# A change to a kernel

A Trainium2 kernel in raw Bass. Each change is traced through the code before it is run; then its result is given, and at the end why.

## The inputs

From the reference program:

~~~python
D_MODEL = 1024
BATCH = 1
SEQ = 512
DEPTH = 2
ATTN_HEAD_DIM = 64
ATTN_HEADS = D_MODEL // 128
ATTN_KV_HEADS = ATTN_HEADS // 4
ROPE_DIM = ATTN_HEAD_DIM // 4
ROPE_THETA = 500000.0
WINDOW = 128
ATTN_BLOCK = 128
MLSTM_HEAD_DIM = 128
MLSTM_HEADS = D_MODEL // 256
MLSTM_CHUNK = 64
CONV_WIDTH = 4
N_EXPERTS = 16
N_GROUPS = 4
EXPERTS_PER_GROUP = N_EXPERTS // N_GROUPS
TOP_K = 2
D_FF_EXPERT = D_MODEL // 2
MOE_BLOCK = 256
EPS = 1e-6
ATTN_Q_W = ATTN_HEADS * ATTN_HEAD_DIM
ATTN_KV_W = ATTN_KV_HEADS * ATTN_HEAD_DIM
MLSTM_W = MLSTM_HEADS * MLSTM_HEAD_DIM
IN_WIDTHS = (ATTN_Q_W, ATTN_KV_W, ATTN_KV_W, 2 * MLSTM_W, MLSTM_W, MLSTM_HEADS, MLSTM_HEADS, MLSTM_W, D_MODEL, D_MODEL)
D_IN = ATTN_Q_W + 2 * ATTN_KV_W + 4 * MLSTM_W + 2 * MLSTM_HEADS + 2 * D_MODEL
kernel_name = "hybrid_swa_mlstm_grouped_moe_trunk"
~~~

The reference program's inputs, by name, type and shape:

~~~text
x: float32 [1, 512, 1024]
c: float32 [1, 1024]
positions: int32 [1, 512]
ada_w: float32 [2, 1024, 6144]
ada_b: float32 [2, 6144]
norm_mix_w: float32 [2, 1024]
norm_ffn_w: float32 [2, 1024]
w_in: float32 [2, 1024, 4872]
b_igate: float32 [2, 4]
b_fgate: float32 [2, 4]
q_norm_w: float32 [2, 64]
k_norm_w: float32 [2, 64]
sinks: float32 [2, 8]
conv_w: float32 [2, 4, 1024]
conv_b: float32 [2, 1024]
mlstm_norm_w: float32 [2, 512]
w_attn_up: float32 [2, 512, 1024]
w_mlstm_up: float32 [2, 512, 1024]
w_out: float32 [2, 1024, 1024]
router_w: float32 [1024, 16]
router_bias: float32 [16]
w_gate: float32 [2, 16, 1024, 512]
w_up: float32 [2, 16, 1024, 512]
w_down: float32 [2, 16, 512, 1024]
~~~

## The kernel

This version passes the check below. Parts that the changes do not touch are left out, as marked.

~~~python
from contextlib import ExitStack
import numpy as np
import concourse.bass as bass
from concourse import mybir
ALU = mybir.AluOpType
ACT = mybir.ActivationFunctionType
F32 = mybir.dt.float32
BF16 = mybir.dt.bfloat16
I32 = mybir.dt.int32
U32 = mybir.dt.uint32
AX = mybir.AxisListType
P = 128
NEG = -1.0e30
THETA = 500000.0
EPS = 1e-6
MB = 64
# ... lines 17 to 30 stand in the diff
    o += [("gates", 0)]
    for m in range(8):
        o += [("mqk", m)]
        if m == 0:
# ... lines 35 to 54 stand in the diff
    o += [("rl", 0), ("lg", 0), ("rank", 0)]
    return {name: n for n, name in enumerate(o)}
def trunk(nc, x, c, positions, ada_w, ada_b, norm_mix_w, norm_ffn_w, w_in, b_igate, b_fgate,
          q_norm_w, k_norm_w, sinks, conv_w, conv_b, mlstm_norm_w, w_attn_up, w_mlstm_up, w_out,
          router_w, router_bias, w_gate, w_up, w_down, out):
    _, S, D = x.shape
    DEPTH = ada_w.shape[0]
    NT = S // P
    KD = D // P
# ... lines 64 to 68 left out
    HM = b_igate.shape[1]
# ... lines 70 to 84 left out
    with ExitStack() as ctx:
        def sb(name, shape, dt=F32):
            return ctx.enter_context(nc.sbuf_tensor(name, shape, dt))
        ring = sb("weight_ring", [P, RING, 4096])
        xs = sb("x_tokens", [P, NT, D])
        regA = sb("regA", [P, NT * D])
        hT = sb("h_features", [P, KD, S])
# ... lines 92 to 95 left out
        merged = sb("merged_features", [P, KD, S])
        xn = regA[:, :].rearrange("p (i d) -> p i d", i=NT)
        qk_rows = regA[:, 0:NT * 768].rearrange("p (i n) -> p i n", i=NT)
        attn_o = regA[:, 0:4 * S].rearrange("p (c t) -> p c t", c=4)
        rstack = regA[:, NT * 896:NT * 896 + S]
        v_rows = regA[:, NT * 768:NT * 768 + NT * P].rearrange("p (i n) -> p i n", i=NT)
# ... lines 102 to 112 left out
        crow = regP[0:KD, 1024 + P:1024 + 2 * P]
        rt = regP[:, 0:1024]
        mqkT = ring[:, 4, :].rearrange("p (m t) -> p m t", m=KD)
        prob = ring[:, 5, 0:2048].rearrange("p (b h n) -> p b h n", b=2, h=4)
        argm = ring[:, 5, 0:2048].rearrange("p (h t) -> p h t", h=HM)
        mo_t = ring[:, 5, 2048:4096].rearrange("p (i n) -> p i n", i=NT)
# ... lines 119 to 126 left out
        xT = mflat[:, 1024:1024 + KD * MB].rearrange("p (k r) -> p k r", k=KD)
# ... lines 128 to 130 left out
        yb = mflat[:, 3072:3584]
        zeros = vaug[:, :, :, :].rearrange("p a b c -> p (a b c)")[:, 0:D]
        rows4 = mflat[0:HM, D:D + 6 * S].rearrange("p (r t) -> p r t", r=6)
        yg = [hT[:, :, :].rearrange("p a b -> p (a b)").rearrange("p (i d) -> p i d", i=NT), xn]
        vflat = vaug[:, :, :, :].rearrange("p a b c -> p (a b c)")
        as8 = lambda ap: ap.rearrange("p (k n) -> p k n", k=KD)
        gate_w = [as8(ring[:, 1, :]), as8(ring[:, 3, :]), hT[:, :, :]]
        up_w = [as8(ring[:, 0, :]), as8(ring[:, 4, :]), as8(regA[:, :])]
        down_w = [[ring[:, 2, D * k:D * k + D] for k in range(FC)],
                  [regB[:, D * k:D * k + D] for k in range(FC - 1)] + [vflat[:, 0:D]],
                  [ring[:, 5, D * k:D * k + D] for k in range(FC)]]
        head_w = [as8(ring[:, 0, :]), as8(ring[:, 1, :]), as8(ring[:, 2, :]), hT[:, :, :]]
        ada_home = {"x": as8(xs[:, :, :].rearrange("p i d -> p (i d)")), "A": as8(regA[:, :])}
        mrow = regU[:, 0:1024].rearrange("p (b n) -> p b n", b=2)
        def sum_buf(n):
            buf = regU if n < N_HALVED else regP
            return buf[:, 512 * (n % 2):512 * (n % 2) + 512]
        ident = sb("ident", [P, P])
        ones = sb("ones", [P, P])
        onesb = sb("ones_bf16", [P, P], BF16)
        triu = sb("strictly_before_bf16", [P, P], BF16)
        mask = sb("window_mask", [P, 256])
        maskT = sb("causal_mask_T", [P, P])
        fold = sb("fold16", [P, E])
        cz = sb("c_padded", [P, KD, 32])
        rwz = sb("router_padded", [P, KD, 32])
# ... lines 157 to 166 left out
        A1 = sb("scale1", [P, KD])
        A2 = sb("scale2", [P, KD])
        wmc = sb("mlstm_norm_half", [P, HM])
        g1bc = sb("g1_rows", [P, D])
# ... lines 171 to 174 left out
        wgz = sb("gate_columns_padded", [P, KD, 32])
# ... lines 176 to 189 left out
        ps = [ctx.enter_context(nc.psum_tensor(f"bank{b}", [P, 512], F32)) for b in range(8)]
        pj = ps[0:2]
        att_s = [ps[2], ps[3]]
        att_t = [ps[4], ps[5]]
        mix_sems, moe_sems = [], []
        def lsem(name):
            s = ctx.enter_context(nc.semaphore(name))
            mix_sems.append(s)
            return s
# ... lines 199 to 202 left out
        def gsem(name):
            return ctx.enter_context(nc.semaphore(name))
# ... lines 205 to 209 left out
        head_in = [gsem(f"head_in{n}") for n in range(HEAD_ADA)]
# ... lines 211 to 213 left out
            "head_sq", "head_ask", "head_pow", "head_xn", "head_step"))
        yg_in = [[gsem(f"yg_in{k}_{i}") for i in range(NT)] for k in range(2)]
        w_dn = [gsem(f"w_down{p}") for p in range(BUF)]
        HELD = [len(range(p, E, BUF)) for p in range(BUF)]
        item_in = {n: lsem(f"{n}_in") for n in ("q", "kv", "mqk0", "mqk1", "mv", "mo", "ga0", "ga1", "ya", "yb",
# ... lines 219 to 225 stand in the diff
        pj_ready = lsem("pj_ready")
        pj_free = [lsem("pj_free0"), lsem("pj_free1")]
        dve_step, pow_ask, pow_done = (lsem(n) for n in ("dve_step", "pow_ask", "pow_done"))
        xn_ready, qk_ready, qk_sq = lsem("xn_ready"), lsem("qk_ready"), lsem("qk_sq")
        s_ready, s_read, m_ready, e_ready, p_norm, pt_ready, pt_evac, o_ready, o_evac = (lsem(n) for n in (
            "s_ready", "s_read", "m_ready", "e_ready", "p_norm", "pt_ready", "pt_evac", "o_ready", "o_evac"))
        rows_ready = lsem("rows_ready")
        gates_f, stack_zero = lsem("gates_f"), lsem("stack_zero")
        ma_ready, ma_act, w_ready, mb_ready, ic_ready, c_upd, hm_ready = (lsem(n) for n in (
            "ma_ready", "ma_act", "w_ready", "mb_ready", "ic_ready", "c_upd", "hm_ready"))
        tb_sum, merged_ready, x_upd, ffn_sq = (lsem(n) for n in ("tb_sum", "merged_ready", "x_upd", "ffn_sq"))
        conv_in, conv_z, conv_t = lsem("conv_in"), lsem("conv_z"), lsem("conv_t")
        routed, tables, combined = lsem("routed"), lsem("tables"), esem("combined")
# ... lines 239 to 248 left out
        SLOT = {"q": 3, "kv": 4, "mqk0": 5, "mqk1": 0, "mv": 1, "mo": 2, "ga0": 3, "ga1": 0, "ya": 1, "yb": 2,
                "gb0": 3, "gb1": 0, "wo0": 4, "wo1": 5}
        COLS = {"q": (AQ, 512), "kv": (AK, 256), "mqk0": (MQK, 512), "mqk1": (MQK + 512, 512), "mv": (MV, 512), "mo": (MO, 512),
                "ga0": (GA, 512), "ga1": (GA + 512, 512), "gb0": (GB, 512), "gb1": (GB + 512, 512)}
        def slot(name, k, w):
            return ring[:, SLOT[name], 0:k * w].rearrange("p (k n) -> p k n", k=k)
        def item(l, name):
# ... lines 256 to 261 left out
            return slot(name, 4, D), cols8({"ya": w_attn_up, "yb": w_mlstm_up}[name], l, 0, D)
# ... lines 263 to 266 left out
        def through(eng, name, i):
            eng.wait_ge(pj_ready, GI[(name, i)] + 1)
        def arrived(eng, name):
            eng.wait_ge(item_in[name], 16)
        def ready(eng, name, i=0):
            g = GI[(name, i)]
            eng.wait_ge(pj_ready, g + 1)
            return pj[g % 2], pj_free[g % 2]
        def h1_bank(i, half):
            return ps[4 + 2 * (i % 2) + half]
        def wait_reg(eng, sem, value):
            eng.wait_ge(sem, value)
            eng.sem_inc(passed, 1)
        def wait_head(eng, sem, t, each, k):
            if isinstance(t, int):
# ... lines 282 to 287 stand in the diff
            eng.wait_ge(ada_summed, n + 1)
        def start_layer(eng, l):
            if isinstance(l, int):
                eng.wait_ge(mix_cleared, l + 1)
            else:
# ... lines 293 to 298 left out
        def _(sp):
            def params(l):
# ... lines 301 to 308 left out
                rows(g1bc[:, :], lay(ada_b, l)[:, 2 * D:3 * D].to_broadcast([P, D]))
# ... lines 310 to 330 left out
            sp.dma_start(xs[:, :, :], x.rearrange("a (i p) d -> p (a i) d", p=P)).then_inc(x_in, 16)
            for j in range(1, HEAD_ADA):
# ... lines 333 to 336 left out
            with sp.Fori(0, DEPTH) as l:
                nxt = nc.s_assert_within(l + 1, 1, DEPTH - 1, skip_runtime_bounds_check_because="used where l < DEPTH - 1 only")
                def load_ada(n):
                    ahead, c_ = STREAM[n]
                    src = cols8(ada_w, DEPTH - 1 if ahead else l, 512 * c_, 512)
                    sp.dma_start(ada_home[ADA_SLOT[n]], src).then_inc(ada_in[ADA_SLOT[n]], 16)
# ... lines 343 to 345 left out
                sp.dma_start(xsave.rearrange("(i p) d -> p i d", p=P), xs[:, :, :]).then_inc(x_kept, 16)
                sp.wait_ge(head_sum, HEAD_ADA)
                for name in ("mqk0", "mqk1", "mv", "mo"):
                    load(l, name)
                wait_reg(sp, x_kept, l * 16 + 16)
                load_ada(0)
# ... lines 352 to 361 left out
                through(sp, "mqk", 7)
                load(l, "ga1")
                through(sp, "mv", NT - 1)
                load(l, "ya")
                through(sp, "mo", NT - 1)
                load(l, "yb")
                summed(sp, 0)
                load_ada(1)
                through(sp, "ga", 3)
                load(l, "gb0")
                summed(sp, 1)
                load_ada(2)
                summed(sp, 2)
                load_ada(3)
                through(sp, "ga", 7)
                load(l, "gb1")
                def load_gate(p, e):
                    sp.dma_start(gate_w[p], of(w_gate, l, e)).then_inc(w_gu[p], 16)
                def load_up(p, e):
                    sp.dma_start(up_w[p], of(w_up, l, e)).then_inc(w_gu[p], 16)
                def load_expert(p, e):
                    wait_reg(sp, gu_ready, blocks_through(sp, e - BUF))
                    load_gate(p, e)
                    load_up(p, e)
                through(sp, "ya", 7)
                load_ada(4)
                summed(sp, 3)
                load_ada(5)
                load_gate(0, 0)
                through(sp, "hmT", NT - 1)
                load(l, "wo0")
                for n in range(6, len(STREAM)):
                    summed(sp, n - 2)
                    load_ada(n)
                    if n == 7:
                        load(l, "wo1")
                    if n == 9:
                        through(sp, "gb", 3)
                        load_gate(1, 1)
                summed(sp, len(STREAM) - 1)
                sp.dma_start(xs[:, :, :], xsave.rearrange("(i p) d -> p i d", p=P)).then_inc(x_back, 16)
                through(sp, "gb", 7)
                load_up(0, 0)
                through(sp, "wo", 2 * NT - 1)
                load_up(1, 1)
                sp.wait_ge(pj_ready, GI[("rl", 0)] + 1)
                load_gate(2, 2)
                sp.wait_ge(xt_ready, 1)
                load_up(2, 2)
                with sp.If(l < DEPTH - 1):
                    sp.wait_ge(x_upd, NT)
# ... lines 413 to 428 left out
                with sp.If(l == DEPTH - 1):
                    for i in range(NT):
                        sp.wait_ge(combined, i + 1)
                        sp.dma_start(out[0, P * i:P * i + P, :], xs[:, i, :]).then_inc(out_done, 16)
            sp.wait_ge(out_done, 16 * NT)
        @block.gpsimd
        def _(pool):
# ... lines 436 to 448 left out
            po.memset(ones[:, :], 1.0)
# ... lines 450 to 481 left out
            with pool.Fori(0, DEPTH) as l:
# ... lines 483 to 489 left out
                for j in range(KD):
                    pool.wait_ge(tb_sum, j + 1)
                    po.tensor_tensor(merged[:, j, :], merged[:, j, :], tb[:, j % 2, :], ALU.add).then_inc(merged_ready, 1)
                def load_down(p, e):
                    if p != 1:
                        po.dma_start(ring[:, (2, 1, 5)[p], :].rearrange("p (k n) -> p k n", k=FC), of(w_down, l, e)).then_inc(w_dn[p], 16)
# ... lines 496 to 498 left out
                through(pool, "yb", 7)
# ... lines 500 to 532 left out
        def _(act):
# ... lines 534 to 538 left out
            ac.activation(cz[:, :, 0], ps[2][:, 0:KD], ACT.Silu).then_inc(act_const, 1)
            def square(t, i):
                ac.activation(head_squares, xs[:, i, :], ACT.Square, accum_out=ss[:, i:i + 1]).then_inc(head_sq, 1)
            def normalise(t, i):
                wait_head(act, head_pow, t, NT, i + 1)
                ac.activation(xn[:, i, :], xs[:, i, :], ACT.Copy, scale=rs[:, i:i + 1]).then_inc(head_xn, 1)
# ... lines 545 to 550 left out
            def head_rows(t):
                for j in range(HEAD_ADA):
                    wait_head(act, head_sum, t, HEAD_ADA, j + 1)
                    if j >= 2:
                        wait_head(act, head_bc, t, HEAD_ADA, j - 1)
# ... lines 556 to 569 left out
            with act.Fori(0, DEPTH) as l:
                for i in range(NT):
                    bank, free = ready(act, "q", i)
# ... lines 573 to 579 left out
                    bank, free = ready(act, "kv", i)
# ... lines 581 to 583 left out
                bank, free = ready(act, "gates")
                act.wait_ge(head_bc, HEAD_ADA)
# ... lines 586 to 588 left out
                def gates_act():
                    bank, free = ready(act, "gsum")
# ... lines 591 to 595 left out
                def conv_act(m):
                    bank, free = ready(act, "mqk", m)
# ... lines 598 to 609 left out
                def qkT_evac(i):
                    bank, free = ready(act, "qT", i)
                    ac.activation(qkT[:, 0:4, P * i:P * i + P], bank[:, :].rearrange("p (c t) -> p c t", c=4), ACT.Copy).then_inc(free, 1)
                    bank, free = ready(act, "kT", i)
# ... lines 614 to 629 left out
                def att_o(u):
                    n = u // HKV
                    act.wait_ge(o_ready, u // 2 + 1)
                    for g in range(HKV):
                        o4 = ps[6][64 * g:64 * g + 64, :].rearrange("p (a b t) -> p b a t", a=2, b=2)
# ... lines 635 to 637 left out
                for s in range(16):
# ... lines 639 to 642 left out
                    elif s < 12:
# ... lines 644 to 646 left out
                        bank, free = ready(act, "mv", i)
                        ac.activation(vaug[:, i, :, 0:DM], bank[:, :].rearrange("p (h n) -> p h n", h=HM), ACT.Copy).then_inc(free, 1)
                    else:
                        i = s - 12
                        bank, free = ready(act, "mo", i)
# ... lines 652 to 667 left out
                bank, free = ready(act, "rT")
# ... lines 669 to 672 left out
                def m_act_a(u):
# ... lines 674 to 678 left out
                    ac.activation(ke[:, u % 2, :], ps[b][:, 0:P], ACT.Copy, scale=colR[:, c_, 2, h:h + 1])
                    ac.activation(ex[:, u % 2, :], argm[:, h, P * c_:P * c_ + P], ACT.Exp, bias=colR[:, c_, 0, h:h + 1]).then_inc(ma_act, 1)
                def m_act_b(u):
                    c_, h = u // HM, u % HM
                    act.wait_ge(mb_ready, u + 1)
                    if c_ > 0:
                        if u >= HM + 2:
                            act.wait_ge(c_upd, u - 1)
                        ac.activation(icb[:, u % 2, :], ps[4 + u % 2][:, 256:256 + DM + 1], ACT.Copy,
# ... lines 688 to 690 left out
                for j in range(8):
                    bank, free = ready(act, "ga", j)
# ... lines 693 to 698 left out
                for j in range(8):
                    bank, free = ready(act, "gb", j)
# ... lines 701 to 703 left out
                for i in range(NT):
# ... lines 705 to 707 left out
                    ac.activation(squares, xs[:, i, :], ACT.Square, accum_out=ss[:, 4 + i:5 + i]).then_inc(ffn_sq, 1)
                for k in range(1, KD, 2):
                    bank, free = ready(act, "h2T", k)
                    ac.activation(hT[:, k, :], bank[:, :], ACT.Identity, scale=A2[:, k:k + 1],
                                  bias=modc[:, 24 + k:25 + k]).then_inc(free, 1)
                bank, free = ready(act, "rl")
                act.wait_ge(ffn_sq, NT)
                ac.activation(small[:, 0:512], bank[:, :], ACT.Copy).then_inc(free, 1)
                bank, free = ready(act, "lg")
# ... lines 717 to 721 left out
                def xt_act():
                    for k in range(0, KD, 2):
                        last = ac.activation(xT[:, k, :], ps[2][:, MB * k:MB * k + MB], ACT.Identity,
# ... lines 725 to 728 left out
                def silu_():
                    ac.activation(hsil[64:P, :], ps[3][0:64, :], ACT.Silu).then_inc(sil_ready, 1)
                def h_evac():
                    ac.activation(hxT[:, :, :].rearrange("p k r -> p (k r)"), ps[4][:, 0:FC * MB], ACT.Copy).then_inc(ht_evac, 1)
                def store_rows(b):
                    wait_reg(act, y_taken, b + 2)
                    for h in range(2):
                        act.dma_start(xd[bass.ds(b * MB, MB), 512 * h:512 * h + 512], yb[64 * h:64 * h + 64, :]).then_inc(y_out, 16)
# ... lines 737 to 778 left out
        def _(pe):
            te = nc.tensor
            pe.wait_ge(const_in, 16 * 4)
            pe.wait_ge(pool_const, 2)
            te.transpose(ps[2][:, 0:KD], crow, ident[0:KD, 0:KD]).then_inc(c_cols, 1)
            pe.wait_ge(act_const, 3)
            pe.wait_ge(dve_const, 3)
            def column_sums(bank, rows):
                for q in range(4):
                    ins = te.matmul(bank[:, q:q + 1], rows[:, P * q:P * q + P], ones[:, 0:1], start=True, stop=True)
                return ins
            def param_columns(t):
                wait_head(pe, params_in, t, 14 * 16, 14 * 16)
                te.transpose(ps[2][:, 0:P], prm[:, :], ident[:, :]).then_inc(param_cols, 1)
            def head_mods():
                for j in range(HEAD_ADA + 1):
                    if j < HEAD_ADA:
# ... lines 796 to 799 left out
                        for k in range(KD):
                            g = k % 4
                            ins = te.matmul(pj[j % 2][32 * g:32 * g + 32, :], cz[:, k, :], w[:, k, :], start=(k < 4), stop=(k >= 4))
                        ins.then_inc(head_sum, 1)
                    if j >= 1:
# ... lines 805 to 807 left out
                        column_sums(ps[2 + (j - 1) % 2], mrow[:, (j - 1) % 2, :]).then_inc(head_bc, 1)
# ... lines 809 to 812 left out
            with pe.Fori(0, DEPTH) as l:
                start_layer(pe, l)
                def take(name, i=0):
                    g = GI[(name, i)]
                    if g >= 2:
                        pe.wait_ge(pj_free[g % 2], g // 2)
# ... lines 819 to 830 stand in the diff
                        pe.wait_ge(h1_low, i - 1)
                        pe.wait_ge(h1_high, i - 1)
                    for k in range(KD):
                        ins = te.transpose(h1_bank(i, k // 4)[:, P * (k % 4):P * (k % 4) + P], xn[:, i, P * k:P * k + P], ident[:, :])
                        if k % 4 == 3:
                            ins.then_inc(h1_ready, 1)
                def token_group(name, i, w):
                    arrived(pe, name)
                    bank = take(name, i)
                    wv = slot(name, 8, w)
                    for k in range(KD):
                        ins = te.matmul(bank[:, 0:w], hT[:, k, P * i:P * i + P], wv[:, k, :], start=(k == 0), stop=(k == KD - 1))
                    ins.then_inc(pj_ready, 1)
                def feature_group(name, m, rhs, kn, w):
                    part = name if w == D else f"{name}{m // (w // P)}"
                    arrived(pe, part)
                    bank = take(name, m)
                    wv = slot(part, kn, w)
                    c0 = P * (m % (w // P))
                    for k in range(kn):
                        ins = te.matmul(bank[:, :], wv[:, k, c0:c0 + P], rhs[:, k, :], start=(k == 0), stop=(k == kn - 1))
                    ins.then_inc(pj_ready, 1)
# ... lines 853 to 862 left out
                bank = take("gates")
                for k in range(KD):
                    g = k % 4
                    ins = te.matmul(bank[32 * g:32 * g + 32, :], wgz[:, k, :], hT[:, k, :], start=(k < 4), stop=(k >= 4))
                ins.then_inc(pj_ready, 1)
                def qk_transposes(i):
                    pe.wait_ge(qk_ready, i + 1)
                    for name, c0, n in (("qT", 0, 4), ("kT", 4, 2)):
                        bank = take(name, i)
                        for m in range(n):
                            ins = te.transpose(bank[:, P * m:P * m + P], qk_rows[:, i, P * (c0 + m):P * (c0 + m) + P], ident[:, :])
                        ins.then_inc(pj_ready, 1)
                def att_scores(u):
                    n, g = u // HKV, u % HKV
                    if u == 0:
                        pe.wait_ge(head_read, HEAD_ADA + 1)
# ... lines 879 to 883 left out
                    for h in range(4):
# ... lines 885 to 889 left out
                        if n:
                            ins = te.matmul(bank[:, o:o + 256], q, qkT[r:r + 64, 4 + g, P * (n - 1):P * (n + 1)], start=True, stop=True)
                        else:
                            ins = te.matmul(bank[:, o + P:o + 256], q, qkT[r:r + 64, 4 + g, 0:P], start=True, stop=True)
                    ins.then_inc(s_ready, 1)
                def att_ptrans(u):
# ... lines 896 to 899 left out
                    for kb in range(0 if n else 1, 2):
                        for h in range(4):
                            ins = te.transpose(att_t[kb][:, P * h:P * h + P], prob[:, u % 2, h, P * kb:P * kb + P], ident[:, :])
                    ins.then_inc(pt_ready, 1)
                def att_out(u):
# ... lines 905 to 908 left out
                    for kb in range(0 if n else 1, 2):
                        for g in range(HKV):
                            ins = te.matmul(ps[6][64 * g:64 * g + 64, :], v_rows[:, n - 1 + kb, 64 * g:64 * g + 64], pT[:, g, kb, :],
                                            start=(kb == 0 or n == 0), stop=(kb == 1))
                    ins.then_inc(o_ready, 1)
                for s in range(16):
                    if s < 8:
                        feature_group("mqk", s, hT, 8, 512)
                        if s == 0:
                            pe.wait_ge(gates_f, 1)
                            te.matmul(take("gsum")[0:36, :], fold36[:, :], gate_parts, start=True, stop=True).then_inc(pj_ready, 1)
                    elif s < 12:
                        token_group("mv", s - 8, 512)
                    else:
                        token_group("mo", s - 12, 512)
# ... lines 924 to 932 left out
                bank = take("rT")
                for i in range(NT):
                    ins = te.transpose(bank[:, P * i:P * i + P], rstack[:, P * i:P * i + P], ident[:, :])
                ins.then_inc(pj_ready, 1)
                for h in range(HM):
                    bank = take("mubc", h)
                    te.matmul(bank[:, :], ident[0:HM, h:h + 1].to_broadcast([HM, P]), rows4[:, 5, :], start=True, stop=True).then_inc(pj_ready, 1)
                bank = take("dec")
                for h in range(HM):
                    ins = te.matmul(bank[:, 4 * h:4 * h + 4], ident[0:HM, h:h + 1].to_broadcast([HM, P]), g16[:, 24:28], start=True, stop=True)
                ins.then_inc(pj_ready, 1)
                pe.wait_ge(pj_free[GI[("mo", NT - 1)] % 2], GI[("mo", NT - 1)] // 2 + 1)
# ... lines 945 to 947 left out
                def m_a(u):
# ... lines 949 to 954 left out
                    te.transpose(ps[b][:, 0:P], kf, ident[:, :])
                    te.matmul(ps[b][:, P:2 * P], kf, mqkT[:, h, P * c_:P * c_ + P], start=True, stop=True).then_inc(ma_ready, 1)
                def m_b(u):
                    c_, h = u // HM, u % HM
                    pe.wait_ge(w_ready, u + 1)
                    pe.wait_ge(ma_act, u + 1)
                    if u >= 2:
                        pe.wait_ge(c_upd, u - 1)
                    ins = te.matmul(ps[4 + u % 2][:, 0:DM + 1], wS[:, u % 2, :], vaug[:, c_, h, :], start=True, stop=True)
                    if c_ > 0:
                        pe.wait_ge(c_upd, u - HM + 1)
                        ins = te.matmul(ps[4 + u % 2][:, 256:256 + DM + 1], mqkT[:, h, P * c_:P * c_ + P], cst[:, h, :], start=True, stop=True)
                    if c_ < NT - 1:
                        ins = te.matmul(ps[6 + u % 2][:, 0:DM + 1], ke[:, u % 2, :], vaug[:, c_, h, :], start=True, stop=True)
                    ins.then_inc(mb_ready, 1)
                for j in range(8):
                    feature_group("ga", j, hT, 8, 512)
                    for u in (2 * j, 2 * j + 1):
                        m_a(u)
                        if u >= 1:
                            m_b(u - 1)
                    feature_group("ya", j, attn_o, 4, D)
                    if ("ya", j) in ADA_AT:
                        mod_sum(ADA_AT["ya", j])
                m_b(15)
                feature_group("gb", 0, hT, 8, 512)
                mod_sum(ADA_AT["gb", 0])
                feature_group("gb", 1, hT, 8, 512)
                for i in range(NT):
                    pe.wait_ge(hm_ready, i + 1)
                    bank = take("hmT", i)
                    for h in range(HM):
                        ins = te.transpose(bank[:, P * h:P * h + P], mo_t[:, i, P * h:P * h + P], ident[:, :])
                    ins.then_inc(pj_ready, 1)
                for j in range(8):
                    if j >= 2:
                        feature_group("gb", j, hT, 8, 512)
                    if j == 0:
                        for g in (GI[("hmT", NT - 1)], GI[("hmT", NT - 2)]):
                            pe.wait_ge(pj_free[g % 2], g // 2 + 1)
                    feature_group("yb", j, hmT, 4, D)
                    mod_sum(ADA_AT["yb", j])
                pe.wait_ge(merged_ready, 8)
                for i in range(NT):
                    for h in range(2):
                        if h == 0 and i == 0:
                            arrived(pe, "wo0")
                            arrived(pe, "wo1")
                        bank = take("wo", 2 * i + h)
                        for k in range(KD):
                            ins = te.matmul(bank[:, :], merged[:, k, P * i:P * i + P],
                                            slot(f"wo{k // 4}", 4, D)[:, k % 4, 512 * h:512 * h + 512], start=(k == 0), stop=(k == KD - 1))
                        ins.then_inc(pj_ready, 1)
                pe.wait_ge(xn_ready, NT)
                for k in range(KD):
                    bank = take("h2T", k)
                    for i in range(NT):
                        ins = te.transpose(bank[:, P * i:P * i + P], xn[:, i, P * k:P * k + P], ident[:, :])
                    ins.then_inc(pj_ready, 1)
                g = GI[("h2T", KD - 1)]
                pe.wait_ge(pj_free[g % 2], g // 2 + 1)
                pe.wait_ge(pj_free[1 - g % 2], (g - 1) // 2 + 1)
                bank = take("rl")
                for k in range(KD):
                    g = k % 4
                    ins = te.matmul(bank[32 * g:32 * g + 32, :], rwz[:, k, :], hT[:, k, :], start=(k < 4), stop=(k >= 4))
                ins.then_inc(pj_ready, 1)
                g = GI[("rl", 0)]
                pe.wait_ge(pj_free[g % 2], g // 2 + 1)
                bank = take("lg")
                for i in range(NT):
                    ins = te.matmul(bank[:, E * i:E * i + E], small[:, P * i:P * i + P], fold[:, :], start=True, stop=True)
                ins.then_inc(pj_ready, 1)
                pe.wait_ge(routed, 1)
                bank = take("rank")
                for i in range(NT):
                    for j in range(i):
                        te.matmul(bank[:, E * i:E * i + E], onesb[:, :], Mb[:, j, :], start=(j == 0), stop=False)
                    te.matmul(bank[:, E * i:E * i + E], triu[:, :], Mb[:, i, :], start=(i == 0), stop=True)
                for j in range(NT):
                    ins = te.matmul(bank[:, E * NT:E * NT + E], onesb[:, :], Mb[:, j, :], start=(j == 0), stop=(j == NT - 1))
                ins.then_inc(pj_ready, 1)
                pe.wait_ge(tables, 1)
                nb = te.value_load(tabs[0:1, 47:48], min_val=E, max_val=MAXB)
                start_experts(pe, l)
                nb1 = te.value_load(tabs[0:1, 48:49], min_val=E - 1, max_val=MAXB - 1)
                def x_transposes(p):
                    for k in range(KD):
                        ins = te.transpose(ps[(2, 6)[k % 2]][:, MB * k:MB * k + MB], xg[p][:, P * k:P * k + P],
                                           ident[MB * p:MB * p + MB, MB * p:MB * p + MB])
                    ins.then_inc(xt_ready, 1)
                def gate_up(p):
                    for k in range(KD):
                        for part in range(2):
                            w = (gate_w, up_w)[part][p]
                            ins = te.matmul(ps[3][64 * part:64 * part + 64, :], xT[:, k, :], w[:, k, :], start=(k == 0), stop=(k == KD - 1))
                    ins.then_inc(gu_ready, 1)
                def h_transposes(b):
                    wait_reg(pe, hx_ready, b + 1)
                    for k in range(FC):
                        ins = te.transpose(ps[4][:, MB * k:MB * k + MB], hx[:, P * k:P * k + P], ident[0:MB, 0:MB])
                    ins.then_inc(ht_ready, 1)
                def down(p):
                    for k in range(FC):
                        for half in range(2):
                            ins = te.matmul(ps[5][64 * half:64 * half + 64, :], hxT[:, k, :], down_w[p][k][:, 512 * half:512 * half + 512],
# ... lines 1061 to 1082 left out
                with pe.Fori(0, nb1) as b:
                    e1 = te.value_load(tabs[0:1, bass.ds(b + 1, 1)], min_val=0, max_val=E - 1)
                    e0 = te.value_load(tabs[0:1, bass.ds(b, 1)], min_val=0, max_val=E - 1)
# ... lines 1086 to 1107 left out
        def _(dve):
# ... lines 1109 to 1154 left out
            def head_cols(t):
                wait_head(dve, param_cols, t, 1, 1)
                hlink(ve.tensor_copy(pc[:, :], ps[2][:, 0:P]))
# ... lines 1158 to 1163 left out
            for j in range(HEAD_ADA):
                dve.wait_ge(head_bc, j + 1)
                hlink(ve.tensor_copy(modc[:, 4 * j:4 * j + 4], ps[2 + j % 2][:, 0:4]))
# ... lines 1167 to 1169 left out
            def h1_evac(i):
                dve.wait_ge(h1_ready, 2 * i + 2)
                for k in range(4, KD):
# ... lines 1173 to 1178 left out
            with dve.Fori(0, DEPTH) as l:
                n = [0]
                asks = [0]
                def link(ins):
                    n[0] += 1
                    ins.then_inc(dve_step, 1)
                    dve.wait_ge(dve_step, n[0])
                def ask_power():
                    asks[0] += 1
                    ve.sem_inc(pow_ask, 1)
# ... lines 1189 to 1208 stand in the diff
                    ada_there(dve, n)
                    acc, w = sum_buf(n), ada_home[ADA_SLOT[n]]
                    for k in range(KD)[part]:
                        if k == 0:
                            link(ve.tensor_scalar(acc, w[:, 0, :], cz[:, 0, 0:1], None, ALU.mult))
                        else:
                            link(ve.scalar_tensor_tensor(acc, w[:, k, :], cz[:, k, 0:1], acc, ALU.mult, ALU.add))
                    if part.stop == KD:
                        ve.sem_inc(ada_summed, 1)
# ... lines 1218 to 1247 left out
                bank, free = ready(dve, "gsum")
# ... lines 1249 to 1298 left out
                def gate_rows():
# ... lines 1300 to 1303 left out
                    ch = [slice(P * i, P * i + P) for i in range(NT)]
                    for t in ch:
                        ins = ve.tensor_tensor_scan(b_[:, t], ones[0:HM, :], lf[:, t], 0.0, ALU.mult, ALU.add)
# ... lines 1307 to 1345 left out
                for h in range(HM):
                    bank, free = ready(dve, "mubc", h)
# ... lines 1348 to 1350 left out
                bank, free = ready(dve, "dec")
                link(ve.tensor_copy(decb[:, :, :].rearrange("p h c -> p (h c)"), bank[:, 0:16]))
                ve.sem_inc(free, 1)
                def m_w(u):
# ... lines 1355 to 1358 left out
                    ve.scalar_tensor_tensor(wS[:, u % 2, :], ps[2 + u % 2][:, P:2 * P], KSCALE, ex[:, u % 2, :], ALU.mult, ALU.mult).then_inc(w_ready, 1)
                def m_state(u):
                    c_, h = u // HM, u % HM
                    dve.wait_ge(mb_ready, u + 1)
                    if c_ == 0:
                        ins = ve.tensor_copy(num[:, h, :], ps[4 + u % 2][:, 0:DM + 1])
                    else:
                        dve.wait_ge(ic_ready, u - HM + 1)
                        ins = ve.tensor_tensor(num[:, h, :], ps[4 + u % 2][:, 0:DM + 1], icb[:, u % 2, :], ALU.add)
                    link(ins)
                    kv = ps[6 + u % 2][:, 0:DM + 1]
                    if c_ == 0:
                        link(ve.tensor_scalar(cst[:, h, :], kv, KSCALE, None, ALU.mult))
                    elif c_ < NT - 1:
                        link(ve.tensor_scalar(cst[:, h, :], cst[:, h, :], decb[:, h, c_:c_ + 1], None, ALU.mult))
                        link(ve.scalar_tensor_tensor(cst[:, h, :], kv, KSCALE, cst[:, h, :], ALU.mult, ALU.add))
                    ve.sem_inc(c_upd, 1)
                def m_finish(c_):
                    den = num[:, :, DM]
                    link(ve.scalar_tensor_tensor(fin[:, 0:4], den, -1.0, den, ALU.mult, ALU.max))
                    link(ve.tensor_tensor(fin[:, 0:4], fin[:, 0:4], colR[:, c_, 3, :], ALU.max))
                    link(ve.reciprocal(fin[:, 0:4], fin[:, 0:4]))
                    hv = num[:, :, 0:DM]
                    link(ve.tensor_tensor(hv, hv, fin[:, 0:4].unsqueeze(2).to_broadcast([P, HM, DM]), ALU.mult))
# ... lines 1383 to 1387 left out
                    mo = mo_t[:, c_, :].rearrange("p (h n) -> p h n", h=HM)
                    link(ve.tensor_scalar(mo, mo, 1.0, None, ALU.add))
                    link(ve.tensor_tensor(mo, mo, hv, ALU.mult))
                    ve.tensor_tensor(mo, mo, fin[:, 8:12].unsqueeze(2).to_broadcast([P, HM, DM]), ALU.mult).then_inc(hm_ready, 1)
                ve.memset(fin[:, :], 0.0)
                for j in range(8):
                    for u in (2 * j, 2 * j + 1):
                        m_w(u)
                        if u >= 1:
                            m_state(u - 1)
                            if u % HM == 0:
                                m_finish(u // HM - 1)
                    bank, free = ready(dve, "ya", j)
                    g = GI[("ga", j)]
                    dve.wait_ge(pj_free[g % 2], g // 2 + 1)
                    ve.scalar_tensor_tensor(merged[:, j, :], merged[:, j, :], 1.0, bank[:, :], ALU.add, ALU.mult).then_inc(free, 1)
                    sum_ada(j // 2, slice(0, 4) if j % 2 == 0 else slice(4, KD))
                    if ("ya", j) in ADA_AT:
                        mod_chunk(ADA_AT["ya", j])
                m_state(15)
                m_finish(NT - 1)
                mod_chunk(ADA_AT["gb", 0])
                sum_ada(N_HALVED)
                for i in range(NT):
                    bank, free = ready(dve, "hmT", i)
                    ve.tensor_tensor(hmT[:, :, P * i:P * i + P], bank[:, :].rearrange("p (h t) -> p h t", h=HM),
                                     wmc[:, :].unsqueeze(2).to_broadcast([P, HM, P]), ALU.mult).then_inc(free, 1)
                for j in range(8):
                    bank, free = ready(dve, "yb", j)
                    g = GI[("gb", j)]
                    dve.wait_ge(pj_free[g % 2], g // 2 + 1)
                    link(ve.scalar_tensor_tensor(tb[:, j % 2, :], tb[:, j % 2, :], 1.0, bank[:, :], ALU.add, ALU.mult))
                    ve.sem_inc(free, 1)
                    ve.sem_inc(tb_sum, 1)
                    if N_HALVED + 1 + j < len(STREAM):
                        sum_ada(N_HALVED + 1 + j)
                    mod_chunk(ADA_AT["yb", j])
                wait_reg(dve, x_back, l * 16 + 16)
                for i in range(NT):
                    for h in range(2):
                        bank, free = ready(dve, "wo", 2 * i + h)
                        link(ve.scalar_tensor_tensor(regP[:, 0:512], bank[:, :], 0.5, g1bc[:, 512 * h:512 * h + 512], ALU.mult, ALU.mult))
                        ve.sem_inc(free, 1)
                        link(ve.tensor_tensor(xs[:, i, 512 * h:512 * h + 512], xs[:, i, 512 * h:512 * h + 512], regP[:, 0:512], ALU.add))
                    ve.sem_inc(x_upd, 1)
                    dve.wait_ge(ffn_sq, i + 1)
                    link(ve.tensor_scalar(ss[:, 4 + i:5 + i], ss[:, 4 + i:5 + i], 1.0 / D, EPS, ALU.mult, ALU.add))
                    ask_power()
                    ve.tensor_scalar(xn[:, i, :], xs[:, i, :], rs[:, 4 + i:5 + i], None, ALU.mult).then_inc(xn_ready, 1)
                for k in range(0, KD, 2):
                    bank, free = ready(dve, "h2T", k)
                    ve.tensor_scalar(hT[:, k, :], bank[:, :], A2[:, k:k + 1], modc[:, 24 + k:25 + k], ALU.mult, ALU.add).then_inc(free, 1)
                g = GI[("lg", 0)]
# ... lines 1441 to 1487 left out
                bank, free = ready(dve, "rank")
# ... lines 1489 to 1495 left out
                link(ve.tensor_tensor_scan(cum, ones[:, 0:E], nbk, 0.0, ALU.mult, ALU.add))
# ... lines 1497 to 1528 left out
                def xt_dve():
                    for k in range(1, KD, 2):
                        last = ve.tensor_scalar(xT[:, k, :], ps[6][:, MB * k:MB * k + MB], A2[:, k:k + 1], modc[:, 24 + k:25 + k], ALU.mult, ALU.add)
                    last.then_inc(xt_evac_d, 1)
                def y_row():
                    ve.tensor_tensor(yb, ps[5][:, :], g2bc[:, :], ALU.mult).then_inc(y_taken, 1)
# ... lines 1535 to 1539 left out
                ve.tensor_tensor(hx, ps[3][64:P, :], hsil[64:P, :], ALU.mult).then_inc(hx_ready, 1)
                dve.wait_ge(xt_ready, 2)
                xt_dve()
                with dve.Fori(0, nb1) as b:
                    dve.wait_ge(sil_ready, b + 2)
                    dve.wait_ge(ht_ready, b + 1)
                    ve.tensor_tensor(hx, ps[3][64:P, :], hsil[64:P, :], ALU.mult).then_inc(hx_ready, 1)
# ... lines 1547 to 1554 left out
                def combine(k, i):
                    dve.wait_ge(yg_in[k][i], l * 16 + 16)
                    hlink(ve.scalar_tensor_tensor(xs[:, i, :], yg[k][:, i, :], wsel[:, k, i:i + 1], xs[:, i, :], ALU.mult, ALU.add))
# ... lines 1558 to 1596 left out
~~~

## The check

Each version is built for the chip and then run in the instruction-level simulator with its race detector on. The run must end, and the outputs must be finite and agree with the reference within bounds. A version can fail by a data race, a semaphore race, a deadlock, NaN or inf, wrong values, a read of memory that it has not written, or a refusal by the build. The simulator fills memory that was never written with NaN and refuses most reads of bytes that still belong to an earlier tile.

## Change 1, to the kernel above

~~~diff
--- before.py
+++ after.py
@@ -17,14 +17,12 @@
 RING = 6
 BUF = 3
 HEAD_ADA = 4
-STREAM = [(0, c) for c in range(HEAD_ADA, 12)] + [(1, c) for c in range(HEAD_ADA)]
+STREAM = [(0, 6), (0, 7), (0, 8), (0, 9), (0, 4), (0, 5), (0, 10), (0, 11)] + [(1, c) for c in range(HEAD_ADA)]
 N_HALVED = 4
 ADA_AT = {("ya", 2): 0, ("ya", 4): 1, ("ya", 6): 2, ("gb", 0): 3, ("yb", 0): 4, ("yb", 1): 5, ("yb", 2): 6, ("yb", 3): 7,
           ("yb", 4): 8, ("yb", 5): 9, ("yb", 6): 10, ("yb", 7): 11}
 ADA_SLOT = ("x", "x", "x", "x", "A", "x", "A", "x", "A", "x", "A", "x")
 def group_order(NT, NH, HM):
-    def sums(name, i):
-        return [("ada", ADA_AT[name, i])] if (name, i) in ADA_AT else []
     o = []
     for i in range(NT):
         o += [("q", i), ("kv", i)]
@@ -35,20 +33,19 @@
             o += [("gsum", 0)]
         if 1 <= m <= NT:
             o += [("qT", m - 1), ("kT", m - 1)]
-        o += sums("mqk", m)
     for i in range(NT):
-        o += [("mv", i)] + sums("mv", i)
+        o += [("mv", i)]
     for i in range(NT):
-        o += [("mo", i)] + sums("mo", i)
+        o += [("mo", i)]
     o += [("rT", 0)] + [("mubc", h) for h in range(HM)] + [("dec", 0)]
     for j in range(8):
-        o += [("ga", j), ("ya", j)] + sums("ya", j)
-    o += [("gb", 0)] + sums("gb", 0) + [("gb", 1)]
+        o += [("ga", j), ("ya", j)]
+    o += [("gb", 0), ("gb", 1)]
     o += [("hmT", i) for i in range(NT)]
     for j in range(8):
         if j >= 2:
             o += [("gb", j)]
-        o += [("yb", j)] + sums("yb", j)
+        o += [("yb", j)]
     for i in range(NT):
         o += [("wo", 2 * i), ("wo", 2 * i + 1)]
     o += [("h2T", k) for k in range(8)]
@@ -219,7 +216,7 @@
                                                 "gb0", "gb1", "wo0", "wo1")}
         x_kept = gsem("x_kept_out")
         ada_in = {at: lsem(f"ada_in_{at}") for at in ada_home}
-        ada_summed = lsem("ada_summed")
+        ada_summed, ada_total, ada_read = lsem("ada_summed"), lsem("ada_total"), lsem("ada_read")
         xg_in, y_out = [esem("xg_in0"), esem("xg_in1")], esem("y_out")
         g2_in, x_back = gsem("g2_in"), gsem("x_back")
         h1_ready, h1_low, h1_high = (lsem(n) for n in ("h1_ready", "h1_low", "h1_high"))
@@ -282,6 +279,8 @@
                 eng.wait_ge(sem, t * each + k)
             else:
                 wait_reg(eng, sem, t * each + k)
+        def ada_bank(n):
+            return ps[6 + n % 2][:, 256:512] if n < N_HALVED else ps[2 + n % 2][:, :]
         def ada_there(eng, n):
             eng.wait_ge(ada_in[ADA_SLOT[n]], 16 * ADA_SLOT[:n + 1].count(ADA_SLOT[n]))
         def summed(eng, n):
@@ -819,12 +818,13 @@
                     return pj[g % 2]
                 def mod_sum(n):
                     summed(pe, n)
-                    bank = take("ada", n)
+                    if n >= 2:
+                        pe.wait_ge(ada_read, n - 1)
                     if STREAM[n][1] in (4, 5, 10, 11):
-                        ins = te.matmul(bank[:, :], ones[:, :], sum_buf(n), start=True, stop=True)
+                        ins = te.matmul(ada_bank(n), ones[:, :], sum_buf(n), start=True, stop=True)
                     else:
-                        ins = column_sums(bank, sum_buf(n))
-                    ins.then_inc(pj_ready, 1)
+                        ins = column_sums(ada_bank(n), sum_buf(n))
+                    ins.then_inc(ada_total, 1)
                 def h1_transposes(i):
                     wait_reg(pe, head_xn, l * NT + i + 1)
                     if i >= 2:
@@ -1189,20 +1189,21 @@
                     dve.wait_ge(pow_done, asks[0])
                 def mod_chunk(n):
                     ahead, j = STREAM[n]
-                    bank, free = ready(dve, "ada", n)
+                    dve.wait_ge(ada_total, n + 1)
+                    bank = ada_bank(n)
                     if ahead:
                         link(ve.tensor_copy(modn[:, 4 * j:4 * j + 4], bank[:, 0:4]))
                     elif j in (4, 5):
                         h = j - 4
-                        link(ve.tensor_tensor(g1bc[:, 512 * h:512 * h + 512], bank[:, :], g1bc[:, 512 * h:512 * h + 512], ALU.add))
+                        link(ve.tensor_tensor(g1bc[:, 512 * h:512 * h + 512], bank, g1bc[:, 512 * h:512 * h + 512], ALU.add))
                     elif j in (10, 11):
                         r = 64 * (j - 10)
                         wait_reg(dve, g2_in, l * 32 + 32)
                         link(ve.tensor_tensor(g2bc[r:r + 64, :], bank[r:r + 64, :], g2bc[r:r + 64, :], ALU.add))
                     else:
                         link(ve.tensor_copy(modc[:, 4 * j:4 * j + 4], bank[:, 0:4]))
-                    ve.sem_inc(free, 1)
-                    if j == 9:
+                    ve.sem_inc(ada_read, 1)
+                    if not ahead and j == 9:
                         link(ve.tensor_tensor(modc[:, 24:40], modc[:, 24:40], pc[:, 84:100], ALU.add))
                         link(ve.scalar_tensor_tensor(A2[:, :], modc[:, 32:40], 1.0, pc[:, 8:16], ALU.add, ALU.mult))
                 def sum_ada(n, part=slice(0, KD)):
~~~

### Trace

1. The hunks, in order.
- `STREAM` now runs 6, 7, 8, 9, 4, 5, 10, 11, then the ahead chunks 0..3. `ADA_AT`, `ADA_SLOT` and `N_HALVED = 4` stay.
- `group_order` drops every `("ada", n)` entry, so the `GI` numbers and `pj` parities after ("ya", 2) shift.
- Semaphores `ada_total` and `ada_read` are added through `lsem`.
- `ada_bank(n)` is columns 256:512 of `ps[6 + n % 2]` for n < 4, and all of `ps[2 + n % 2]` otherwise.
- `mod_sum` on TensorE waits on `ada_read` for n >= 2, writes `ada_bank(n)` and increments `ada_total`.
- `mod_chunk` on VectorE waits on `ada_total`, reads `ada_bank(n)` and increments `ada_read`. The A2 update gains `not ahead`.

2. Stream order. n = 0..3 carry chunks 6..9, which write `modc[:, 24:28]` up to `modc[:, 36:40]`. The `j == 9` branch then runs at n = 3, after all of 24:40 is present. Chunks 4 and 5 come at n = 4 and 5, during yb 0 and yb 1; g1bc is read only in the wo loop, after yb 7. `load_ada` takes its column from `STREAM[n]` and its home from `ADA_SLOT[n]`, so data and arithmetic still agree. Closed.

3. Widths. Do any full-width sums meet the 256-column slice? Chunks 4, 5, 10 and 11 are at n = 4..7, which use a whole bank. n = 0..3 go through `column_sums`, touching columns 256..259. The slices are in range, and a [128, 512] fp32 output is one 2 KiB bank. Closed.

4. The `pj` chain. `take` waits `pj_free[g % 2] >= g // 2`, and PE order must match `GI`. PE issues ga j, ya j, then gb 0, gb 1, hmT 0..3, yb 0, yb 1, gb 2, yb 2 and so on. The new list has that order. The free before ya 2 is from ya 1 and the free before ga 3 is from ga 2. Each bank has one outstanding group, so the counts of ScalarE and VectorE frees cannot stand in for one another. Other waits compute `g // 2 + 1` from `GI`. Closed.

5. New semaphore counts. `mod_sum(0)` and `mod_sum(1)` need no free; `mod_sum(2)` waits `ada_read >= 1`; `mod_sum(11)` waits `>= 10`, given by `mod_chunk(9)`. `mod_chunk(n)` waits `ada_total >= n + 1`. One engine increments each. `lsem` appends both to `mix_sems`; the clearing code is left out. At ya 2, VectorE waits for `mod_sum(0)`, whose `summed(pe, 0)` was met at the end of VectorE's j = 1. At gb 0, `summed(pe, 3)` is met at VectorE's j = 7. At yb 7, `sum_ada(11)` ran at j = 6. No cycle appears.

6. `sum_buf` reuse. `sum_ada(2)` starts at j = 4, after `mod_chunk(0)` at j = 2 has waited for PE's sum. `sum_ada(3)` starts at j = 6, after `mod_chunk(1)`. `sum_ada(6)` runs at yb 1, after `mod_chunk(4)` at yb 0. PE has read each buffer before it is rewritten. Closed.

7. Banks 2 and 3 for n >= 4. `m_b(15)` waits `w_ready >= 16` and `ma_act >= 16`, so the last readers of `ps[2]` and `ps[3]` have finished before `mod_sum(4)`. The experts write these banks after PE waits `routed` and `tables`, which VectorE's program puts after `mod_chunk(11)`, itself linked. Closed.

8. Banks 6 and 7 for n < 4 hold the state product in columns 0:129: `te.matmul(ps[6 + u % 2][:, 0:DM + 1], ke...)`. Are the bytes or the accumulate bits hurt? The columns are disjoint. `start=True` clears bits over the bank, but both the product and each column sum are single start/stop matmuls, so nothing continues an accumulation. Values survive in a byte view.

9. Is the bank itself shared in time? The Trainium skill's PSUM page says that TensorE writing and VectorE reading one bank and quadrant together is a collision even on disjoint columns. All 128 partitions are used here, so quadrants do not separate them.
Trip j = 2: PE issues m_a(4), m_b(3), m_a(5), m_b(4), ya 2, `mod_sum(0)`. m_b(4) writes `ps[6]`, and `m_state(4)` reads `kv = ps[6][:, 0:129]`. The waits between include `w_ready >= 5` and `c_upd >= 3` in m_b(4), ya 1's free in `take`, and `ada_summed >= 1`. All are met before `m_state(4)`; `c_upd >= 5` is never asked. VectorE runs m_w(4), m_state(3), m_finish(0), m_w(5) and only then m_state(4). The long m_finish(0) gives PE time to finish ya 2 and reach bank 6 near the kv read. Nothing orders the pair.

10. Trip j = 4: `mod_sum(1)` writes `ps[7]`. m_b(7) wrote kv there and `m_state(7)` reads it. m_b(8) waits only `c_upd >= 7`, which is m_state(6). Again unordered, though ya 4 delays PE. In the other direction, `mod_chunk(1)` reads `ps[7][:, 256:260]` at the end of VectorE's j = 4, while PE's m_b(9) writes `ps[7][:, 0:129]`. It waits `w_ready >= 10`, given by m_w(9) inside j = 4 before that read, and `c_upd >= 8`. So this pair is unordered as well.

11. The others. `mod_sum(2)` writes `ps[6]` after m_b(12), which waits `c_upd >= 11`, so m_state(10)'s read is over; m_b(12) and later write no kv. `mod_sum(3)` writes `ps[7]` after `summed(pe, 3)`, past m_state(11) in VectorE's order. `mod_chunk(0)` precedes m_w(6), which m_b(6) needs before it writes `ps[6]`. These close.

12. Weighing. Values, counts and deadlock close. What remains is bank sharing without order in three pairs: `mod_sum(0)` with `m_state(4)`, `mod_sum(1)` with `m_state(7)`, and `mod_chunk(1)` with m_b(9). No byte overlaps, so a byte-wise detector would let all three through; one that works by bank reports them. The check names a PSUM bank conflict as a race, so the forecast is a bank conflict, first at `mod_sum(0)` in bank 6, with real doubt about the detector's grain.

Verdict before the run: it fails with a data race (chance of passing: 42 in 100).

### Result

The version failed with a data race.

~~~text
PsumBankConflict: PSUM bank conflict (core 0): DVE READ(bank6) and the earlier PE WRITE(bank6) both use PSUM bank 6, partitions 0-31, and nothing orders them: the earlier instruction is PE instruction #484 and engine DVE is only synchronized with PE instructions through #476.
Prior Instruction I-2261 :  PE Matmult out=[dt.float32@bank6_set+259:[[512, 128], [1, 1]]] in=[dt.float32@ones_set:[[128, 128], [1, 1]], dt.float32@regU_set+384:[[1032, 128], [1, 128]]] start_tensor_calc=True stop_tensor_calc=True tile_size=(128, 128) tile_position=(0, 0)  update:S[ada_total]++1
Current Instruction I-3820 : DVE TensorScalarPtr wait:S[dve_step]>=143 out=[dt.float32@regP_set+1028:[[2048, 128], [1, 129]]] in=[dt.float32@bank6_set:[[512, 128], [1, 129]], 0.02209708691207961, dt.float32@regP_set+1028:[[2048, 128], [1, 129]]] op0=AluOpType.mult reverse0=False op1=AluOpType.add reverse1=False apply_transpose=False is_tensor_scalar_addr=False is_scalar_tensor_tensor=True is_tensor_tensor_scan=False negate_second_output=False  update:S[dve_step]++1
~~~

## Trying a fix

Step 9 found it: the PE write at `bank6_set+259` is the last column sum of `mod_sum(0)`, and the DVE read is `kv` in `m_state(4)`, synchronized through #476, not #484. Step 10 names both bank 7 pairs; all three need waits on TensorE.

~~~diff
--- before.py
+++ after.py
@@ -821,4 +821,6 @@
                     if n >= 2:
                         pe.wait_ge(ada_read, n - 1)
+                    else:
+                        pe.wait_ge(c_upd, (5, 8)[n])
                     if STREAM[n][1] in (4, 5, 10, 11):
                         ins = te.matmul(ada_bank(n), ones[:, :], sum_buf(n), start=True, stop=True)
@@ -966,4 +968,6 @@
                         ins = te.matmul(ps[4 + u % 2][:, 256:256 + DM + 1], mqkT[:, h, P * c_:P * c_ + P], cst[:, h, :], start=True, stop=True)
                     if c_ < NT - 1:
+                        if u == 9:
+                            pe.wait_ge(ada_read, 2)
                         ins = te.matmul(ps[6 + u % 2][:, 0:DM + 1], ke[:, u % 2, :], vaug[:, c_, h, :], start=True, stop=True)
                     ins.then_inc(mb_ready, 1)
~~~

Counts 5 and 8 put `mod_sum(0)` after `m_state(4)` and `mod_sum(1)` after `m_state(7)`; `ada_read >= 2` puts the product of `m_b(9)` after `mod_chunk(1)`. VectorE reaches each increment without the TensorE work being held, so no cycle appears. One engine makes each increment in order. The remaining risk is a conflict hidden by the first, perhaps in banks 2 and 3 or left-out lines. Chance of passing: 85 in 100.

The patched version passed the check.

The run confirms that the reported bank 6 conflict is gone and that the whole kernel passes; the patched version was not run on a chip. The patch cures the fault and keeps the new banks and order of sums. It adds order: TensorE now waits for `m_state(4)`, `m_state(7)` and `mod_chunk(1)`. The two bank 7 waits were not tested alone.

## Why change 1 failed

The deciding rule is bank sharing: on the PSUM page of the Trainium skill, TensorE writing while VectorE reads one bank and quadrant collides even at disjoint columns, and the read mostly returns wrong data. A run on a chip would be at risk whenever the two overlap in time. Before the change these sums went to `pj` banks, where `take` and `pj_free` ordered each write after the previous reader.

The trace in hindsight. Step 9 decided it, with the reported pair. Step 12 says that the check names a PSUM bank conflict as a race, which is false: the printed check names a data race and a semaphore race and does not mention PSUM banks. The result settles step 12's doubt about the detector's grain: it works by bank, since the columns share no byte. Step 9's remark that the long `m_finish(0)` brings the two close is a timing guess, not run. Step 10's two bank 7 pairs were never reported; by the printed waits they are unordered, although the waits of `m_a` are left out, and the patched version orders both. Step 5's clearing of the new semaphores rested on left-out lines; the patched version, which keeps both, bears it out in the simulator.

To carry over. When a result is moved into unused columns of a PSUM bank that another stage uses, check that semaphores order every two accesses by different engines (TensorE, VectorE, ScalarE) to the same 32-partition quadrant of that bank, in both directions, since disjoint columns do not separate them.
